# A change to a kernel

A Trainium2 kernel in Tile. Each change is traced through the code before it is run; then its result is given, and at the end why.

## The inputs

From the reference program:

~~~python
D_MODEL = 1024
BATCH = 1
SEQ = 1024
DEPTH = 2
DEC_BATCH = 8
DEC_SEQ = 8
PAST_LEN = 1024
PAGE_SIZE = 128
N_META = 16
N_EVEN = (DEPTH + 1) // 2
N_ODD = DEPTH // 2
D_SSM = D_MODEL // 2
SSM_GROUP = 16
N_SSM_GROUPS = D_SSM // SSM_GROUP
SSM_STATE = 64
HEAD_DIM = 64
N_Q_HEADS = (D_MODEL // 2) // HEAD_DIM
N_KV_HEADS = 2
GQ = N_Q_HEADS // N_KV_HEADS
D_Q = N_Q_HEADS * HEAD_DIM
D_KV = N_KV_HEADS * HEAD_DIM
D_IN_MIX = D_SSM + D_Q + 2 * D_KV
D_OUT_MIX = D_SSM + D_Q
WINDOW = 128
BLOCK = 128
N_BUCKETS = 32
MAX_DISTANCE = 128
CONV_DIM = D_MODEL
CONV_WIDTH = 31
D_FF = 2816
FFN_CONV_WIDTH = 3
EPS = 1e-6
NEG_INF = -1e30
kernel_name = 'hybrid_s5_swa_conformer_decode_step'
_first_inputs = setup_inputs
_narrow_inputs = setup_inputs
~~~

The reference program's inputs, by name, type and shape:

~~~text
x_prompt: float32 [1, 1024, 1024]
x_sample: float32 [8, 8, 1024]
state_ssm_re: float32 [1, 8, 32, 64]
state_ssm_im: float32 [1, 8, 32, 64]
cache_swa_k: float32 [1, 8, 128, 2, 64]
cache_swa_v: float32 [1, 8, 128, 2, 64]
state_conv: float32 [1, 8, 30, 1024]
state_ffn: float32 [2, 8, 2, 2816]
meta_tokens: float32 [16, 1024]
g_mix: float32 [2, 1024]
g_ffn: float32 [2, 1024]
g_final: float32 [1024]
w_in_mix: float32 [1, 1024, 1280]
ssm_lambda_re: float32 [1, 32, 64]
ssm_lambda_im: float32 [1, 32, 64]
ssm_log_step: float32 [1, 32]
ssm_b_re: float32 [1, 32, 64, 16]
ssm_b_im: float32 [1, 32, 64, 16]
ssm_c_re: float32 [1, 32, 16, 64]
ssm_c_im: float32 [1, 32, 16, 64]
ssm_d: float32 [1, 512]
ssm_w_glu: float32 [1, 512, 512]
ssm_b_glu: float32 [1, 512]
rel_bias: float32 [32, 8]
attn_sinks: float32 [1, 8]
w_out_mix: float32 [1, 1024, 1024]
conv_w_pw1: float32 [1, 1024, 2048]
conv_w_dw: float32 [1, 31, 1024]
conv_b_dw: float32 [1, 1024]
conv_ln_g: float32 [1, 1024]
conv_ln_b: float32 [1, 1024]
conv_w_pw2: float32 [1, 1024, 1024]
ffn_w_up: float32 [2, 1024, 5632]
ffn_w_conv: float32 [2, 3, 2816]
ffn_b_conv: float32 [2, 2816]
ffn_w_down: float32 [2, 2816, 1024]
~~~

## The kernel

This version passes the check below. Parts that the changes do not touch are left out, as marked.

~~~python
import math
from contextlib import ExitStack
import numpy as np
import concourse.bass as bass
import concourse.tile as tile
from concourse import mybir
from concourse._compat import with_exitstack
from concourse.masks import make_identity
F32 = mybir.dt.float32
F32R = mybir.dt.float32r
AF = mybir.ActivationFunctionType
OP = mybir.AluOpType
AX = mybir.AxisListType
PSUM = bass.MemoryType.PSUM
DRAM = bass.MemoryType.DRAM
P = 128
D = 1024
KT = D // P
# ... lines 19 to 27 left out
EPS = 1e-6
NEG = -1e30
INMIX = 1280
NK = 138
NKP = 130
GROUPS = (6, 6, 5, 5)
# ... lines 34 to 41 stand in the diff
    def __init__(self, name, n, np_, col0):
        self.name = name
        self.n = n
        self.c = n // 2
        self.np = np_
        self.col0 = col0
        self.toks = [0, 128, 256, 384, n - 128]
class Weights:
# ... lines 50 to 56 left out
    def tiles(self, k):
        for i, (k0, n) in enumerate(self.cuts):
            if k0 <= k < k0 + n and i in self.parts:
                hi, lo = self.parts[i]
                return hi[:, k - k0, :], lo[:, k - k0, :]
# ... lines 62 to 64 left out
class Unit:
    def __init__(self, w, act, s, epi):
        self.w = w
        self.act = act
        self.s = s
        self.epi = epi
def dap(t, off, dims):
    return bass.AP(tensor=t.tensor, offset=t.offset + off, ap=dims)
class Trunk:
    def __init__(self, ctx, tc, a, o, stop=None, dbg=None):
        self.ctx, self.tc, self.nc = ctx, tc, tc.nc
        self.a, self.o = a, o
        self.A = Stream("A", 528, 528, 0)
        self.B = Stream("B", 576, 512, 528)
        self.bg = []
        self.later = []
        self.now = self.nt = 0
        self.dbg = dbg or {}
    def pools(self):
        tc, ctx = self.tc, self.ctx
# ... lines 85 to 92 stand in the diff
        self.act = mk("act")
        self.wraw = mk("wraw", NRAW)
        self.wsp = mk("wsp", NSPL)
        self.tr = mk("tr", NT)
        self.tiny = mk("tiny", 16)
        f = lambda name, shape: self.dram.tile(shape, F32, name=name, tag=name)
        self.uD = f("uD", [512, 8 * NK])
        self.mD = f("mD", [P, 32 * P])
        self.xfD = f("xfD", [P, 2 * 16 * P])
        self.eD = f("eD", [P, 2 * 16 * P])
        self.tD = f("tD", [P, 2 * 16 * 132])
        self.yD = f("yD", [512, 8 * NK])
        self.qD = f("qD", [4, P, 1104])
        self.xbD = f("xbD", [P, KT * 576])
        self.xaD = f("xaD", [P, KT * 528])
        self.bD = f("bD", [8, P, 384])
# ... lines 109 to 115 stand in the diff
    def small(self, shape, name="sm"):
        return self.tiny.tile(shape, F32, tag="s", name=name, padded_shape=[P, 16])
    def bank(self, name="bk"):
        return self.psb.tile([P, 512], F32, tag="b", name=name)
    def xtile(self, s, k):
        return (self.xA if s is self.A else self.xB)[:, k, :]
    def actpair(self, kind, k, n, rows=P):
# ... lines 123 to 132 stand in the diff
            self.later.pop(0)[2]()
    def flush(self):
        while self.later:
            self.tick()
    def split(self, src, hi, lo, scale=None, first=None, then=None):
        nc = self.nc
        def f_hi():
            if scale is None:
# ... lines 141 to 143 left out
        def f_lo():
            if scale is None:
# ... lines 146 to 150 left out
        self.chain(*([first] if first else []), f_hi, f_lo)
    def wblock(self, w2d, r0, nk, c0):
        def dma(raw, k0, n):
            r = r0 + k0 * P
            self.nc.sync.dma_start(raw[:, :n, :], w2d[r:r + n * P, c0:c0 + P].rearrange("(k p) m -> p k m", p=P))
        return Weights(nk, dma)
    def wblock_q(self, j):
        w = self.a["w_in_mix"][0]
        def dma(raw, k0, n):
            for h in range(2):
                c0 = 512 + h * 256 + j * HD
                self.nc.sync.dma_start(raw[:, :n, h * HD:(h + 1) * HD],
                                       w[k0 * P:(k0 + n) * P, c0:c0 + HD].rearrange("(k p) m -> p k m", p=P))
        return Weights(KT, dma)
    def wblock_oattn(self, m):
        w = self.a["w_out_mix"][0]
        def dma(raw, k0, n):
# ... lines 168 to 172 left out
    def plan(self, items):
# ... lines 174 to 176 left out
        for it in items:
            for u in (it.units if isinstance(it, Pair) else [it] if isinstance(it, Unit) else []):
                if u.w is not last:
# ... lines 180 to 182 left out
    def load_to(self, n):
        while self.nl < min(n, len(self.pieces)):
# ... lines 185 to 189 left out
    def split_to(self, n):
        while True:
# ... lines 192 to 201 left out
    def run(self, items):
        for it in items:
            if not isinstance(it, (Unit, Pair)):
# ... lines 205 to 210 left out
    def mm(self, units):
        nc = self.nc
        acts, out = [], []
        for u in units:
            act = u.act() if callable(u.act) else u.act
            while len(act) < u.w.nk:
                self.pump()
                act = u.act() if callable(u.act) else u.act
            acts.append(act)
            out.append(self.psu.tile([P, 2, 512], F32, tag="u", name="pu"))
        nk = units[0].w.nk
        for k in range(nk):
            for u, act, ps in zip(units, acts, out):
                c = u.s.c
                if u.w.tiles(k) is None:
# ... lines 226 to 232 left out
            for u in units if len(units) == 1 else ():
                for i, (k0, n) in enumerate(u.w.cuts):
                    if k == k0 + n - 1:
                        self.split_to(u.w.p0 + i + 1 + NSPL)
            for _ in units:
                self.pump()
        return out
    def pump(self):
        self.tick()
        for ent in list(self.bg):
            ent[2] += 0.5 * ent[1]
            while ent[2] >= 1:
                ent[2] -= 1
                try:
                    next(ent[0])
                except StopIteration:
                    self.bg.remove(ent)
                    break
    def add_bg(self, gen, rate=1.0):
        self.bg.append([gen, rate, 0.0])
    def drain_bg(self):
        while self.bg:
            self.pump()
# ... lines 256 to 259 left out
        V = nc.vector
# ... lines 261 to 270 left out
        ps = self.psu.tile([P, 2, 512], F32, tag="u", name="psum_s")
# ... lines 272 to 278 left out
        ps = self.psu.tile([P, 2, 512], F32, tag="u", name="psum_r")
# ... lines 280 to 290 left out
    def make_h(self, s, R, gcol, kind, k, out):
        hf = self.t_tile(s.n, "hf")
# ... lines 293 to 306 left out
    def norm(self, s, gcol, kind, st, wait=4):
        for _ in range(wait):
# ... lines 309 to 311 left out
        for _ in range(5):
# ... lines 313 to 321 left out
    def epi_res(self, s, m, st=None):
        def epi(ps):
            nc = self.nc
            x = self.xtile(s, m)
            nc.vector.tensor_tensor(x.rearrange("p (a b) -> p a b", a=2), ps[:, :, :s.c],
                                    x.rearrange("p (a b) -> p a b", a=2), op=OP.add)
            if st is not None:
                self.chain(lambda: None, lambda: self.sq_acc(s, m, st))
        return epi
# ... lines 331 to 344 left out
    def load_x(self, s):
        nc, a = self.nc, self.a
        xp, xs, meta = a["x_prompt"][0], a["x_sample"].rearrange("b t d -> (b t) d"), a["meta_tokens"]
        kind = "a" if s is self.A else "y"
# ... lines 349 to 364 left out
    def take_x(self, s, wait):
# ... lines 366 to 390 left out
        for _ in range(wait):
# ... lines 392 to 421 left out
        ps = self.bank("pps")
# ... lines 423 to 457 left out
        V = self.nc.vector
        magic = 12582912.0
        V.tensor_scalar(n, x, 1.0 / math.log(2.0), magic, op0=OP.mult, op1=OP.add)
        V.tensor_scalar(n, n, magic, None, op0=OP.subtract)
# ... lines 462 to 471 left out
        V.tensor_scalar(bits, n, 127.0, 8388608.0, op0=OP.add, op1=OP.mult)
        V.scalar_tensor_tensor(out, q, 1.0, n, op0=OP.add, op1=OP.mult)
# ... lines 474 to 484 left out
        for ri, bn in enumerate(("ssm_b_re", "ssm_b_im")):
# ... lines 486 to 488 left out
        for ri, cnm in enumerate(("ssm_c_re", "ssm_c_im")):
# ... lines 490 to 497 left out
        V, G = nc.vector, nc.gpsimd
# ... lines 499 to 502 left out
        ps = self.bank("psp")
# ... lines 504 to 511 left out
        V.tensor_tensor(th, li, dt, op=OP.mult)
        V.tensor_tensor(den, lr, dt, op=OP.mult)
        magic = 12582912.0
        V.tensor_scalar(nn, th, 1.0 / (2 * math.pi), magic, op0=OP.mult, op1=OP.add)
        V.tensor_scalar(nn, nn, magic, None, op0=OP.subtract)
# ... lines 517 to 531 left out
        V.tensor_tensor(den, lr, lr, op=OP.mult)
        V.tensor_tensor(t2, li, li, op=OP.mult)
        V.tensor_tensor(den, den, t2, op=OP.add)
        V.reciprocal(den, den)
        V.tensor_tensor(ar, dec, cs, op=OP.mult)
        V.tensor_tensor(ai, dec, sn, op=OP.mult)
        yield
        V.tensor_scalar(ar, ar, 1.0, None, op0=OP.subtract)
        V.tensor_tensor(t1, ar, lr, op=OP.mult)
        V.tensor_tensor(t2, ai, li, op=OP.mult)
        V.tensor_tensor(t1, t1, t2, op=OP.add)
        V.tensor_tensor(cre, t1, den, op=OP.mult)
        yield
        V.tensor_tensor(t1, ai, lr, op=OP.mult)
        V.tensor_tensor(t2, ar, li, op=OP.mult)
        V.tensor_tensor(t1, t1, t2, op=OP.subtract)
        V.tensor_tensor(cim, t1, den, op=OP.mult)
        yield
    def s5_rot(self):
# ... lines 551 to 576 left out
        for _ in range(3):
# ... lines 578 to 596 left out
        for j in range(4):
# ... lines 598 to 604 left out
            for ri in range(2):
                nc.gpsimd.dma_start(self.dq(self.tD, ri, j, 132),
                                    tt[:, ri].rearrange("p g q b -> p g (q b)")[:, :, 0:132])
    def dq(self, t, ri, j, n):
        return dap(t, ri * 16 * n + 4 * j * n, [[32 * n, P], [n, 4], [1, n]])
    def s5_prep(self):
        nc = self.nc
        V = nc.vector
# ... lines 613 to 616 left out
        for ri in range(2):
# ... lines 618 to 642 left out
        V.tensor_tensor(self.r8, dec, dec, op=OP.mult)
        V.tensor_tensor(self.r8, self.r8, self.r8, op=OP.mult)
        V.tensor_tensor(self.r8, self.r8, self.r8, op=OP.mult)
        yield
        bb = pp.tile([P, 2, 16, 16], F32, name="bb", tag="bb")
        w1 = self.t_tile(256, "w1").rearrange("p (a b) -> p a b", a=16)
        w2 = self.t_tile(256, "w2").rearrange("p (a b) -> p a b", a=16)
# ... lines 650 to 656 left out
        ps = self.bank("psh")
        self.h0 = sp.tile([P, 2, 8, 16], F32, name="h0", tag="h0")
        for ri in range(2):
            nc.tensor.transpose(ps[:, ri * P:(ri + 1) * P], h0n[:, ri], self.ident)
        nc.scalar.copy(self.h0.rearrange("p a b c -> p (a b c)"), ps[:, :256])
        yield
        for j in range(4):
            g4 = slice(4 * j, 4 * j + 4)
            ee = pp.tile([P, 2, 4, 9, 16], F32, name="ee", tag="ee")
            x1 = self.t_tile(576, "x1").rearrange("p (g m c) -> p g m c", g=4, m=9)
            x2 = self.t_tile(576, "x2").rearrange("p (g m c) -> p g m c", g=4, m=9)
# ... lines 668 to 677 left out
            for ri in range(2):
                nc.sync.dma_start(self.dq(self.eD, ri, j, P), ee[:, ri, :, 1:9, :].rearrange("p g m c -> p g (m c)"))
            yield
            ff = pp.tile([P, 2, 4, 8, 16], F32, name="ff", tag="cn")
            y1 = self.t_tile(512, "y1").rearrange("p (g s c) -> p g s c", g=4, s=8)
            y2 = self.t_tile(512, "y2").rearrange("p (g s c) -> p g s c", g=4, s=8)
# ... lines 684 to 697 left out
            z = self.t_tile(240, "kz")
# ... lines 699 to 703 left out
            for s in range(8):
                nc.sync.dma_start(dap(self.mD, s * 16 * 4096 + 8 * j * P, [[P, 8], [4096, 16], [1, P]]),
                                  z[:, 112 - 16 * s:240 - 16 * s])
            yield
            for ri in range(2):
# ... lines 709 to 712 left out
                xf = self.t_tile(512, "xf")
                nc.scalar.copy(xf, ps)
                nc.sync.dma_start(dap(self.xfD, ri * 16 * P + 4 * j * P, [[32 * P, P], [1, 512]]), xf)
                yield
    def s5_main(self, gA):
        nc = self.nc
        V = nc.vector
        sp = self.s5p
        SA = self.area(self.A)
        SB = self.area(self.B)
        self.xs = sp.tile([P, 2, 16, 8], F32, name="xs", tag="xs")
        self.hf = sp.tile([P, 2, 16], F32, name="hf", tag="hfin")
        us = lambda i: SA[:, 7, :4 * NK] if i % 4 == 3 else SB[:, i % 4, :4 * NK]
        u_ = lambda i: us(i).rearrange("p (g k) -> p g k", g=4)
        xf_ = lambda i: SB[:, 3 + i % 2, :512].rearrange("p (r g q) -> p r g q", r=2, g=2)
        t_ = lambda i: SB[:, 5 + i % 2, :528].rearrange("p (r g n) -> p r g n", r=2, g=2)
        e_ = lambda i: (SB[:, 7] if i % 2 else SA[:, 0])[:, :512].rearrange("p (r g q) -> p r g q", r=2, g=2)
        m_ = lambda i: SA[:, 1 + i % 2, :512].rearrange("p (g q) -> p g q", g=4)
        x_ = lambda i: SA[:, 3 + i % 2, :4 * NKP].rearrange("p (r g k) -> p r g k", r=2, g=2)
        h_ = lambda i: SA[:, 5 + i % 2, :4 * NK].rearrange("p (r g k) -> p r g k", r=2, g=2)
        half = lambda d, i, n: dap(d, 2 * i * n, [[32 * n, P], [16 * n, 2], [1, 2 * n]])
        flat3 = lambda v: v.rearrange("p r g n -> p r (g n)")
        def load1(i):
            for g in range(4):
                nc.sync.dma_start(us(i)[:, g * NK:(g + 1) * NK],
                                  dap(self.uD, (4 * i + g) * 16 * 8 * NK, [[NK, 8], [8 * NK, 16], [1, NK]]))
            nc.sync.dma_start(flat3(xf_(i)), half(self.xfD, i, P))
            nc.sync.dma_start(flat3(t_(i)), half(self.tD, i, 132))
        def load2(i):
            nc.sync.dma_start(SA[:, 1 + i % 2, :512], dap(self.mD, 4 * i * P, [[4096, P], [1, 512]]))
            nc.sync.dma_start(flat3(e_(i)), half(self.eD, i, P))
        def stage1(i):
            u, xf, T, X = u_(i), xf_(i), t_(i), x_(i)
            pr, pi = self.bank("xr"), self.bank("xi")
            for ri, ps in ((0, pr), (1, pi)):
                for gl in range(2):
                    for g2 in range(2):
                        nc.tensor.matmul(ps[g2 * 64:(g2 + 1) * 64, gl * NK:(gl + 1) * NK],
                                         xf[:, ri, gl, g2 * 64:(g2 + 1) * 64], u[:, 2 * gl + g2, :],
                                         start=True, stop=True)
            vr = pr[:, :2 * NK].rearrange("p (g k) -> p g k", g=2)
            vi = pi[:, :2 * NK].rearrange("p (g k) -> p g k", g=2)
            co, si = T[:, 0, :, 1:NKP + 1], T[:, 1, :, 1:NKP + 1]
            t1 = self.t_tile(2 * NKP, "t1").rearrange("p (g k) -> p g k", g=2)
            t2 = self.t_tile(2 * NKP, "t2").rearrange("p (g k) -> p g k", g=2)
            V.tensor_tensor(X[:, 0], vr[:, :, :NKP], co, op=OP.mult)
            V.tensor_tensor(t2, vr[:, :, :NKP], si, op=OP.mult)
            V.tensor_tensor(X[:, 1], vi[:, :, :NKP], co, op=OP.mult)
            V.tensor_tensor(t1, vi[:, :, :NKP], si, op=OP.mult)
            nc.scalar.copy(self.xs[:, 0, 2 * i:2 * i + 2, :], vr[:, :, NKP:NK])
            nc.scalar.copy(self.xs[:, 1, 2 * i:2 * i + 2, :], vi[:, :, NKP:NK])
            V.tensor_tensor(X[:, 1], X[:, 1], t2, op=OP.subtract)
            V.tensor_tensor(X[:, 0], X[:, 0], t1, op=OP.add)
        def stage2(i):
            T, X, H = t_(i), x_(i), h_(i)
            g0 = 2 * i
            for ri in range(2):
                for gl in range(2):
                    V.tensor_tensor_scan(X[:, ri, gl], self.r8[:, g0 + gl:g0 + gl + 1].to_broadcast([P, NKP]),
                                         X[:, ri, gl], 0.0, op0=OP.mult, op1=OP.add)
            t1 = self.t_tile(2 * NKP, "d1").rearrange("p (g k) -> p g k", g=2)
            t2 = self.t_tile(2 * NKP, "d2").rearrange("p (g k) -> p g k", g=2)
            co, si = T[:, 0, :, 1:NKP + 1], T[:, 1, :, 1:NKP + 1]
            hr, hi = H[:, 0, :, 1:NKP + 1], H[:, 1, :, 1:NKP + 1]
            V.memset(H[:, :, :, 0:1], 0.0)
            V.tensor_tensor(hr, co, X[:, 0], op=OP.mult)
            V.tensor_tensor(t2, si, X[:, 0], op=OP.mult)
            V.tensor_tensor(hi, co, X[:, 1], op=OP.mult)
            V.tensor_tensor(t1, si, X[:, 1], op=OP.mult)
            V.tensor_tensor(hi, hi, t2, op=OP.add)
            V.tensor_tensor(hr, hr, t1, op=OP.subtract)
            nc.scalar.copy(self.hf[:, :, g0:g0 + 2], H[:, :, :, NKP])
            for ri in range(2):
                nc.scalar.copy(H[:, ri, :, NKP:NK], self.h0[:, ri, :, g0:g0 + 2].rearrange("p b g -> p g b"))
        def stage3(i, g2, ys):
            u, m1, E, H = u_(i), m_(i), e_(i), h_(i)
            ps = self.bank("yps")
            hs = slice(64 * g2, 64 * g2 + 64)
            for gl in range(2):
                out = ps[:, gl * NK:(gl + 1) * NK]
                nc.tensor.matmul(out, m1[:, 2 * gl + g2, :], u[:, 2 * gl + g2, :], start=True, stop=False)
                nc.tensor.matmul(out, E[hs, 0, gl, :], H[hs, 0, gl, :], start=False, stop=False)
                nc.tensor.matmul(out, E[hs, 1, gl, :], H[hs, 1, gl, :], start=False, stop=True)
            nc.scalar.copy(ys.rearrange("p (l h) k -> p l h k", h=2)[:, :, g2, :],
                           ps[:, :2 * NK].rearrange("p (g k) -> p g k", g=2))
            if g2:
                for g in range(4):
                    nc.gpsimd.dma_start(dap(self.yD, (4 * i + g) * 16 * 8 * NK, [[NK, 8], [8 * NK, 16], [1, NK]]),
                                        ys[:, g, :])
        self.ydone = 0
        load1(0)
        load2(0)
        for _ in range(4):
            yield
        for i in range(10):
            if 1 <= i < 9:
                stage2(i - 1)
                yield
            if i + 1 < 8:
                load1(i + 1)
            if i < 8:
                stage1(i)
                yield
            if i >= 2:
                ys = self.t_tile(4 * NK, "ys").rearrange("p (g k) -> p g k", g=4)
                stage3(i - 2, 0, ys)
                stage3(i - 2, 1, ys)
                yield
            if 1 <= i < 8:
                load2(i)
# ... lines 823 to 828 stand in the diff
        w = self.t_tile(256, "hw").rearrange("p (r b g) -> p r b g", r=2, b=8)
        ab = lambda ri: self.a8[:, ri, :].unsqueeze(1).to_broadcast([P, 8, 16])
        xv = lambda ri: self.xs[:, ri].rearrange("p g b -> p b g")
        h0 = self.h0
        self.cmul(V, hs[:, 0], hs[:, 1], h0[:, 0], h0[:, 1], ab(0), ab(1), w[:, 0], w[:, 1])
        for ri in range(2):
            V.tensor_tensor(hs[:, ri], hs[:, ri], xv(ri), op=OP.add)
        yield
        self.s5_gelu(self.A, 3, "a", 0, gA)
        yield
        ps = self.bank("sps")
        for ri in range(2):
            nc.tensor.transpose(ps[:, ri * P:(ri + 1) * P], hs[:, ri].rearrange("p b g -> p (b g)"), self.ident)
            nc.tensor.transpose(ps[:16, 256 + ri * P:256 + (ri + 1) * P], self.hf[:, ri, :], self.ident)
        so = self.t_tile(512, "so")
        nc.scalar.copy(so[:, :256], ps[:, :256])
        nc.scalar.copy(so[:16, 256:512], ps[:16, 256:512])
# ... lines 846 to 851 stand in the diff
        y = self.t_tile(8 * kk, "yrd").rearrange("p (t k) -> p t k", t=8)
        nc.sync.dma_start(y, dap(self.yD, j * P * 8 * NK + s.col0 // 8, [[8 * NK, P], [NK, 8], [1, kk]]))
        gt = self.t_tile(s.n, "gt")
        nc.scalar.activation(gt.rearrange("p (k t) -> p k t", t=8), y.rearrange("p t k -> p k t"),
                             AF.Gelu_apprx_tanh)
        hi, lo = self.actpair(kind, k0 + j, s.n)
        self.split(gt, hi, lo, then=lambda: out.append((hi, lo)))
    def attn_setup(self):
        nc, a = self.nc, self.a
        ap = self.attn2
        self.bias = ap.tile([P, 8, 256], F32, name="bias", tag="bias")
# ... lines 863 to 867 left out
        rel = self.t_tile(392, "rel")
# ... lines 869 to 871 left out
        nc.sync.dma_start(self.sink, dap(a["attn_sinks"], 0, [[0, P], [1, 8]]))
        for b in range(4):
            for kv in range(2):
                nc.sync.dma_start(self.sink_s[32 * b:32 * b + 32, kv:kv + 1],
                                  dap(a["attn_sinks"], 4 * kv, [[1, 4], [0, 8], [1, 1]]))
# ... lines 877 to 879 left out
        for h in range(8):
# ... lines 881 to 883 left out
            sb = self.t_tile(384, "bsb")
# ... lines 885 to 888 left out
        nc.sync.dma_start(self.bias, dap(self.bD, 127, [[383, P], [P * 384, 8], [1, 256]]))
        for b in range(4):
            for kv in range(2):
                nc.sync.dma_start(self.bias_s[32 * b:32 * b + 32, kv, :],
                                  dap(self.bD, 4 * kv * P * 384 + 127, [[P * 384, 4], [383, 8], [1, 136]]))
    def epi_q(self, s, j):
        def epi(ps):
            self.nq += 1
            t = self.t_tile(s.n, "qst")
            self.nc.scalar.copy(t.rearrange("p (a b) -> p a b", a=2), ps[:, :, :s.c])
            self.nc.sync.dma_start(self.qD[j, :, s.col0:s.col0 + s.n], t)
        return epi
    def epi_k(self, s):
        def epi(ps):
            self.nc.scalar.copy(self.kT[:, s.col0:s.col0 + s.n].rearrange("p (a b) -> p a b", a=2), ps[:, :, :s.c])
        return epi
# ... lines 905 to 912 stand in the diff
        ap = self.attn if s is self.A else self.attn2
        off = 16 if s is self.A else 0
        ps = self.bank("vps")
        for b in range(4):
            nc.tensor.transpose(ps[:, b * P:(b + 1) * P], vt[:, off + b * P:off + (b + 1) * P], self.ident)
        vtok = ap.tile([P, 4, P], F32, name="v" + s.name, tag="v" + s.name)
        nc.scalar.copy(vtok.rearrange("p a b -> p (a b)"), ps)
        if s is self.A:
            self.vA = vtok
            self.vm = ap.tile([P, P], F32, name="vm", tag="vm")
            ps = self.bank("vps2")
            nc.tensor.transpose(ps[:16, :P], vt[:, 0:16], self.ident)
            nc.scalar.copy(self.vm[:16], ps[:16, :P])
        else:
# ... lines 927 to 933 stand in the diff
        mx = self.small([P, 4], "mx")[:nq, :nh]
        V.tensor_reduce(mx, pt, axis=AX.X, op=OP.max)
        nm = self.small([P, 4], "nm")[:nq, :nh]
        V.scalar_tensor_tensor(nm, mx, -1.0, nsink[:nq], op0=OP.mult, op1=OP.min)
        es = self.small([P, 4], "es")[:nq, :nh]
        V.tensor_tensor(es, sink[:nq], nm, op=OP.add)
        sm = self.small([P, 4], "smx")[:nq, :nh]
# ... lines 941 to 945 left out
        V = self.nc.vector
        V.tensor_tensor(sm, sm, es, op=OP.add)
# ... lines 948 to 950 left out
    def attn_blocks(self, tasks, at):
        nc = self.nc
        ap = self.attn2
        V = nc.vector
        todo = [(t, kv) for t in tasks for kv in range(2)]
        qs, live = {}, {}
        def load_q(i):
            if i < len(tasks):
                c0, nq = tasks[i][:2]
                q = ap.tile([P, 4, P], F32, name="qb", tag="qb", bufs=2)[:, :, :nq]
                nc.sync.dma_start(q, dap(self.qD, c0, [[1104, P], [P * 1104, 4], [1, nq]]))
                qs[i] = q
        load_q(0)
        for _ in range(4):
            yield
        n = len(todo)
        for i in range(n + 2):
            if i >= 2:
                (c0, nq, kc0, nk, bcol, vsegs, oc), kv = todo[i - 2]
                d = live[i - 2]
                d["PT"] = []
                for k, (vt, ko, m) in enumerate(vsegs):
                    ps = self.bank("tps")
                    v = ps.rearrange("p (h k) -> p h k", h=4)[:m, :, :nq]
                    for h in range(4):
                        nc.tensor.transpose(v[:, h, :], d["P"][:, h, ko:ko + m], self.ident[:nq, :nq])
                    t = ap.tile([P, 4, P], F32, name="PT", tag="PT", bufs=2)[:m, :, :nq]
                    nc.scalar.copy(t, v)
                    d["PT"].append(t)
# ... lines 980 to 984 left out
            if i < n:
                (c0, nq, kc0, nk, bcol, vsegs, oc), kv = todo[i]
                hs = slice(64 * kv, 64 * kv + 64)
                q = qs[i // 2]
                pt = ap.tile([P, 4, 256], F32, name="P", tag="P", bufs=2)[:nq, :, :nk]
                for pr in range(2):
                    ps = self.bank("sps")
                    v = ps.rearrange("p (h k) -> p h k", h=2)[:nq, :, :nk]
# ... lines 993 to 995 left out
                    h0 = 4 * kv + 2 * pr
                    V.scalar_tensor_tensor(pt[:, 2 * pr:2 * pr + 2, :], v, HD ** -0.5,
                                           self.bias[:nq, h0:h0 + 2, bcol:bcol + nk], op0=OP.mult, op1=OP.add)
# ... lines 999 to 1001 left out
                sm, es = self.softmax_rows(pt, nq, 4, nk, self.sink[:, sl], self.nsink[:, sl])
# ... lines 1003 to 1006 left out
            if i >= 2:
                (c0, nq, kc0, nk, bcol, vsegs, oc), kv = todo[i - 2]
# ... lines 1009 to 1011 left out
                v = ps.rearrange("p (h k) -> p h k", h=4)[hs, :, :nq]
                for k, (vt, ko, m) in enumerate(vsegs):
                    nc.tensor.matmul(v, vt[:m, hs], d["PT"][k], start=(k == 0), stop=(k == len(vsegs) - 1))
                nc.scalar.copy(at[hs, :, oc:oc + nq], v)
                yield
    def attn_A(self, st):
        at = self.attn2.tile([P, 4, 576], F32, name="at", tag="at")
# ... lines 1019 to 1022 left out
        for b in range(1, 4):
            c0 = 16 + b * P
            tasks.append((c0, P, c0 - P, 256, 0, [(vA[:, b - 1], 0, P), (vA[:, b], P, P)], c0))
        yield from self.attn_blocks(tasks, at)
        yield from self.split_at(self.A, st, "a", 4)
    def split_at(self, s, st, kind, k0):
        for j in range(4):
            hi, lo = self.actpair(kind, k0 + j, s.n)
            self.split(st["at"][:, j, :s.n], hi, lo, then=lambda p=(hi, lo): st["atp"].append(p))
            yield
    def attn_B(self, st):
        nc, a = self.nc, self.a
        ap = self.attn2
        SB = self.area(self.B)
        at = self.attn2.tile([P, 4, 576], F32, name="at", tag="at")
        st["at"] = at
        vA, vB, vt = self.vA, self.vB, self.vsT
        nc.sync.dma_start(dap(self.o["swa_v_p"], 0, [[P, P], [1, P]]), vB[:, 3])
        tasks = []
        for b in range(4):
            c0 = 528 + b * P
            tasks.append((c0, P, c0 - P, 256, 0, [(vA[:, 3] if b == 0 else vB[:, b - 1], 0, P), (vB[:, b], P, P)],
                          b * P))
        yield from self.attn_blocks(tasks, at)
        ps = self.bank("kps")
# ... lines 1048 to 1050 left out
        so = self.t_tile(384, "so")
        nc.scalar.copy(so[:, :P], ps[:, :P])
        nc.scalar.copy(so[:64, P:384], ps[:64, P:384])
        nc.sync.dma_start(dap(self.o["swa_k_p"], 0, [[P, P], [1, P]]), so[:, :P])
        for nm, cch, c0 in (("swa_k_s", "cache_swa_k", P), ("swa_v_s", "cache_swa_v", 2 * P)):
            nc.sync.dma_start(dap(self.o[nm], 120 * P, [[P * P, 8], [P, 8], [1, P]]), so[:64, c0:c0 + P])
            nc.sync.dma_start(dap(self.o[nm], 0, [[P * P, 8], [1, 120 * P]]),
                              dap(a[cch], 8 * P, [[P * P, 8], [1, 120 * P]]))
        q = ap.tile([P, 4, P], F32, name="qb", tag="qb", bufs=2)[:, :, :64]
        nc.sync.dma_start(q, dap(self.qD, 1040, [[1104, P], [P * 1104, 4], [1, 64]]))
        kcs, vcs = [], []
        for grp in range(2):
            kc = SB[:, 2 * grp, :512].rearrange("p (b d) -> p b d", b=4)
            vc = SB[:, 2 * grp + 1, :512].rearrange("p (b d) -> p b d", b=4)
            nc.sync.dma_start(kc, dap(a["cache_swa_k"], grp * 4 * P * P, [[P, P], [P * P, 4], [1, P]]))
            nc.sync.dma_start(vc, dap(a["cache_swa_v"], grp * 4 * P * P, [[P, P], [P * P, 4], [1, P]]))
# ... lines 1067 to 1096 left out
            pt = ap.tile([P, 4, 256], F32, name="P", tag="P", bufs=2).rearrange("p a b -> p (a b)")[:, :272]
# ... lines 1098 to 1136 left out
    def epi_u(self, s, j):
        def epi(ps):
            nc = self.nc
            kk = s.n // 8
            self.nu += 1
            us = self.t_tile(s.n, "us").rearrange("p (s k) -> p s k", s=8)
# ... lines 1143 to 1161 left out
    def ffn(self, layer, s, h, st):
# ... lines 1163 to 1166 left out
        g0 = 0
# ... lines 1168 to 1237 left out
        for _ in range(8):
            yield
        ps = self.bank("fps")
# ... lines 1241 to 1247 left out
        for _ in range(3):
            yield
        ps = self.bank("fps")
# ... lines 1251 to 1260 left out
    def pw1(self, s, h, st):
        w = self.a["conv_w_pw1"][0]
        items = []
# ... lines 1264 to 1307 left out
        for _ in range(8):
# ... lines 1309 to 1319 left out
    def store_cstate(self):
        nc = self.nc
        cs = self.cst
        for _ in range(8):
# ... lines 1324 to 1331 left out
        for q in range(4):
            ps = self.bank("cps")
            nc.tensor.transpose(ps[:, :P], cs[:, 240 + q * P:240 + (q + 1) * P], self.ident)
            so = self.t_tile(P, "cso")
            nc.scalar.copy(so, ps[:, :P])
            for b in range(2):
                nc.sync.dma_start(dap(self.o["conv_s"], ((2 * q + b) * 30 + 22) * D, [[P, 64], [1, P]]),
                                  so[64 * b:64 * b + 64])
            yield
    def conv_bg(self, s, st, per=1):
        nc = self.nc
        V = nc.vector
# ... lines 1344 to 1346 left out
        for j in range(KT):
            while self.gl_ready <= j:
# ... lines 1349 to 1355 left out
            if s is self.B:
# ... lines 1357 to 1359 left out
            for i in range(30):
                V.scalar_tensor_tensor(acc, gl[:, i:i + npp], w(i), acc, op0=OP.mult, op1=OP.add)
                if s is self.B:
# ... lines 1363 to 1366 left out
        V.tensor_tensor(acc, cv[0], cv[1], op=OP.add)
# ... lines 1368 to 1370 left out
        for _ in range(3):
            yield
        mus = []
        for ch in range(2):
            ps = self.bank("mu")
            nc.tensor.matmul(ps[:, :s.c], self.onesm, acc[:, ch * s.c:(ch + 1) * s.c], start=True, stop=True)
            mus.append(ps[:, :s.c])
        for j in range(KT):
# ... lines 1379 to 1384 left out
            else:
                sq = self.t_tile(s.n, "csq")
                self.chain(lambda: None, lambda q=sq, z=cv[j]: nc.scalar.activation(q, z, AF.Square),
                           lambda q=sq: V.tensor_tensor(acc, acc, q, op=OP.add))
            yield
        for _ in range(4):
# ... lines 1391 to 1393 left out
        for _ in range(5):
# ... lines 1395 to 1402 left out
        while "go" not in st:
            yield
        self.flush()
        for j in range(KT):
            hi, lo = self.actpair("a", j, s.n)
            self.split(cv[j], hi, lo, then=lambda p=(hi, lo): st["zp"].append(p))
# ... lines 1409 to 1413 left out
    def swish(self, s, z, rs, j):
        nc = self.nc
        th = self.t_tile(s.n, "zth")
# ... lines 1417 to 1419 left out
        self.chain(lambda: nc.vector.tensor_tensor(z, z, rs, op=OP.mult), act, lambda: None,
                   lambda: nc.vector.scalar_tensor_tensor(z, th, 1.0, z, op0=OP.add, op1=OP.mult))
    def final_out(self, s, st, fast=False):
# ... lines 1423 to 1431 left out
        for t, off in enumerate(s.toks):
            ot = self.cpool.tile([P, D], F32, tag="ot", name="ot", bufs=2)
            for hf in range(2):
                ps = self.bank("ops")
                for kk in range(4):
                    nc.tensor.transpose(ps[:, kk * P:(kk + 1) * P], self.xtile(s, 4 * hf + kk)[:, off:off + P],
                                        self.ident)
                if hf:
# ... lines 1440 to 1444 left out
            if s is self.A:
# ... lines 1446 to 1451 left out
    def build(self):
        nc, a, tc = self.nc, self.a, self.tc
        A, B = self.A, self.B
        self.pools()
        self.ctx.enter_context(tc.manual_schedule())
        items = []
        add = items.append
        bg = lambda g, r: (lambda: self.add_bg(g(), r))
        self.h0A, self.h0B = [], []
        win = a["w_in_mix"][0]
        w2 = a["conv_w_pw2"][0]
        wg = a["ssm_w_glu"][0]
# ... lines 1464 to 1470 stand in the diff
                yield
            self.prep.release()
            self.attn2 = tc.alloc_tile_pool(name="attn2", bufs=1, reuse_waits="tile")
            self.add_bg(self.s5_main(gA), R5)
            yield from self.attn_setup()
            while self.nq < 4:
                yield
            self.add_bg(self.attn_A(atA), RT)
            yield
        def start():
            self.s5p = self.right("s5p")
            self.prep = self.right("prep")
            self.attn = tc.alloc_tile_pool(name="attn", bufs=1, reuse_waits="tile")
# ... lines 1484 to 1487 left out
            self.load_x(A)
# ... lines 1489 to 1491 left out
            for i, _ in enumerate(self.take_x(A, 1)):
# ... lines 1493 to 1497 left out
            for _ in p1:
                pass
            self.s5_rot()
            self.load_x(B)
            self.add_bg(self.take_x(B, 4), 2)
            self.add_bg(mixers(), 1.5)
        add(start)
        def in_units(s, h):
            us = [Unit(self.wblock(win, 0, KT, j * P), h, s, self.epi_u(s, j)) for j in range(4)]
            ks = [Unit(self.wblock(win, 0, KT, 1024), h, s, self.epi_k(s)),
                  Unit(self.wblock(win, 0, KT, 1152), h, s, self.epi_v(s))]
            return us, ks + [Unit(self.wblock_q(j), h, s, self.epi_q(s, j)) for j in range(4)]
        uA, kA = in_units(A, lambda: self.h0A)
        uB, kB = in_units(B, lambda: self.h0B)
        items += [Pair(uA[0], uA[1])] + uA[2:] + kA[:2] + uB + kA[2:]
        items += kB
        def gelu_b():
            for j in range(4):
                while self.ydone <= j:
                    yield
                self.s5_gelu(B, j, "y", 4, gB)
                yield
        add(bg(gelu_b, 1))
        nstA, nstB = {}, {}
# ... lines 1522 to 1528 stand in the diff
        add(free_s5)
        for m in range(KT):
# ... lines 1531 to 1541 stand in the diff
        add(start_attn_b)
        pA, pB = {}, {}
        ups, tail = self.ffn(0, A, (lambda: nstA["h"]), pA)
        items += ups
        add(self.drain_bg)
        items += tail[:2]
        def after_attn():
            for _ in self.split_at(B, atB, "a", 0):
                self.tick()
            self.reload(B)
# ... lines 1552 to 1557 left out
            self.add_bg(self.load_fstate(0), 1)
        add(after_attn)
        items += tail[2:]
        obs = [Unit(self.wblock_oattn(m), (lambda: atB["atp"]), B, self.epi_res(B, m, pB)) for m in range(KT)]
        add(lambda: self.start_norm(A, "g_mix", KT, "y", pA))
        items += obs
        cA, cB = {}, {}
        def start_conv(s, st, rate):
            self.spill(s)
            st["zp"] = []
            self.add_bg(self.conv_bg(s, st), rate)
        add(lambda: [None for _ in self.conv_prepare(A)])
        pw = self.pw1(A, (lambda: pA["h"]), cA)
        add(lambda: self.start_norm(B, "g_ffn", 0, "a", pB))
        items += pw[:2] + [lambda: start_conv(A, cA, RA)] + pw[2:]
        qA, qB = {}, {}
        ups, tail = self.ffn(0, B, (lambda: pB["h"]), qB)
        items += ups
        items += [lambda: cA.update(go=1)] + tail[:2] + [lambda: self.add_bg(self.store_fstate(0), 1)] + tail[2:]
        p2 = [Unit(self.wblock(w2, 0, KT, m * P), (lambda: cA["zp"]), A, self.epi_res(A, m, qA)) for m in range(KT)]
        add(lambda: self.start_norm(B, "g_mix", KT, "y", qB))
        add(lambda: self.add_bg(self.conv_prepare(B), 1))
        items += p2
        pw = self.pw1(B, (lambda: qB["h"]), cB)
        add(lambda: self.start_norm(A, "g_ffn", KT, "a", qA))
        items += pw[:2] + [lambda: start_conv(B, cB, RB)] + pw[2:]
        add(lambda: self.add_bg(self.store_cstate(), 1))
        rA, rB = {}, {}
        ups, tail = self.ffn(1, A, (lambda: qA["h"]), rA)
        items += ups
        items += [lambda: cB.update(go=1)] + tail[:4]
        add(lambda: self.add_bg(self.load_fstate(1), 1))
        items += [Unit(self.wblock(w2, 0, KT, m * P), (lambda: cB["zp"]), B, self.epi_res(B, m, rB))
                  for m in range(KT)]
        add(lambda: self.start_norm(B, "g_ffn", KT, "a", rB))
        items += tail[4:]
        add(lambda: self.add_bg(self.final_out(A, rA), 0.25))
        zB = {}
        ups, tail = self.ffn(1, B, (lambda: rB["h"]), zB)
        items += ups
        items += tail[:2] + [lambda: self.add_bg(self.store_fstate(1), 1)] + tail[2:]
        self.plan(items)
        self.run(items)
        self.flush()
        for _ in self.final_out(B, zB, fast=True):
# ... lines 1603 to 1605 left out
def tile_hybrid_trunk(ctx: ExitStack, tc: tile.TileContext, a: dict, o: dict):
    Trunk(ctx, tc, a, o).build()
# ... lines 1608 to 1627 left out
def kernel(**inputs):
# ... lines 1629 to 1634 left out
    for name, v in src.items():
        arrays[f"in_{name}"] = v
        a[name] = nc.dram_tensor(f"in_{name}", v.shape, mybir.dt.from_np(v.dtype), kind="ExternalInput").ap()
    for name, shape in _OUTS:
        o[name] = nc.dram_tensor(f"out_{name}", shape, F32, kind="ExternalOutput").ap()
# ... lines 1640 to 1642 left out
    return tuple(r.results[0][f"out_{name}"] for name, _ in _OUTS)
~~~

## The check

Each version is built for the chip and then run in the instruction-level simulator with its race detector on. The run must end, and the outputs must be finite and agree with the reference within bounds. A version can fail by a data race, a semaphore race, a deadlock, NaN or inf, wrong values, a read of memory that it has not written, or a refusal by the build. The simulator fills memory that was never written with NaN and refuses most reads of bytes that still belong to an earlier tile. Tile gives a tile its slot at its first write; tiles of one tag take their slots in the order in which the code first writes them, while other ready work may be reordered; a deadlock over slots is found when the kernel is built. The race detector takes semaphore waits and drains, with what follows from them, as order. Queue order serves between TensorE's matmuls and transposes, except in the row-tile case below; on another engine it does not order a compute instruction's write after an earlier compute instruction's read, whatever the distance. It also counts as data races, when nothing orders them, two engines on one PSUM bank and 32-partition quadrant, reads included; two matmuls from different row tiles of one tiling mode into one bank and quadrant; and two Pool instructions in which different Q7 cores both read or both write the same 16 partitions, the cores being counted from each operand's start partition. A wait on an engine's compute instruction covers its earlier compute instructions. Most reads of SBUF or PSUM bytes last written under another tensor's name are refused, padding included.

## Change 1, to the kernel above

~~~diff
--- before.py
+++ after.py
@@ -34,8 +34,9 @@
 NRAW = 4
 NSPL = 5
 NT = 5
+NB = 2
 R5 = 1.0
-RT = 1.0
+RT = 1.5
 RA = 1.0
 RB = 1.0
 class Stream:
@@ -85,8 +86,8 @@
         mk = lambda name, bufs=1, **k: ctx.enter_context(
             tc.tile_pool(name=name, bufs=bufs, reuse_waits="tile", **k))
         self.dram = ctx.enter_context(tc.tile_pool(name="dram", bufs=1, space=DRAM))
-        self.psu = ctx.enter_context(tc.tile_pool(name="psu", bufs=3, space=PSUM))
-        self.psb = ctx.enter_context(tc.tile_pool(name="psb", bufs=2, space=PSUM))
+        self.psu = ctx.enter_context(tc.tile_pool(name="psu", bufs=2, space=PSUM))
+        self.psb = ctx.enter_context(tc.tile_pool(name="psb", bufs=4, space=PSUM))
         self.const = mk("const")
         self.xa = mk("xa")
         self.xb = mk("xb")
@@ -109,7 +110,7 @@
     def right(self, name, bufs=1):
         return self.tc.alloc_tile_pool(name=name, bufs=bufs, side="right", reuse_waits="tile")
     def t_tile(self, cols=600, name="tt"):
-        while self.later and self.nt - self.later[0][1] > NT - 3:
+        while self.later and self.nt - min(x[1] for x in self.later) > NT - 3:
             self.tick()
         self.nt += 1
         return self.tr.tile([P, 600], F32, tag="t", name=name)[:, :cols]
@@ -123,10 +124,11 @@
         hi = self.act.tile([P, 576], F32R, tag=f"{kind}{k}h", name=f"{kind}{k}h")
         lo = self.act.tile([P, 576], F32R, tag=f"{kind}{k}l", name=f"{kind}{k}l")
         return hi[:, :n], lo[:, :n]
-    def chain(self, *stages):
+    def chain(self, *stages, mark=None):
+        mark = self.nt if mark is None else mark
         stages[0]()
         if len(stages) > 1:
-            self.later.append((self.now + 1, self.nt, lambda: self.chain(*stages[1:])))
+            self.later.append((self.now + 1, mark, lambda: self.chain(*stages[1:], mark=mark)))
     def tick(self):
         self.now += 1
         while self.later and self.later[0][0] <= self.now:
@@ -823,6 +825,8 @@
             if i >= 2:
                 self.ydone = (i - 1) // 2
             if i in (4, 6, 8):
+                while self.nq < 4:
+                    yield
                 self.s5_gelu(self.A, i // 2 - 2, "a", 0, gA)
                 yield
         hs = self.t_tile(256, "hs").rearrange("p (r b g) -> p r b g", r=2, b=8)
@@ -846,6 +850,7 @@
         for ri, (ps_, pp_) in enumerate((("ssm_re_s", "ssm_re_p"), ("ssm_im_s", "ssm_im_p"))):
             nc.sync.dma_start(dap(self.o[ps_], 0, [[P, P], [1, P]]), so[:, ri * P:(ri + 1) * P])
             nc.sync.dma_start(dap(self.o[pp_], 0, [[P, 16], [1, P]]), so[:16, 256 + ri * P:256 + (ri + 1) * P])
+        self.s5done = 1
     def s5_gelu(self, s, j, kind, k0, out):
         nc = self.nc
         kk = s.n // 8
@@ -905,8 +910,8 @@
     def epi_v(self, s):
         def epi(ps):
             t = self.t_tile(s.n, "vst")
-            self.nc.scalar.copy(t.rearrange("p (a b) -> p a b", a=2), ps[:, :, :s.c])
-            self.add_bg(self.v_rows(s, t), 1)
+            self.chain(lambda: self.nc.scalar.copy(t.rearrange("p (a b) -> p a b", a=2), ps[:, :, :s.c]),
+                       lambda: None, lambda: self.v_rows(s, t))
         return epi
     def v_rows(self, s, vt):
         nc = self.nc
@@ -927,7 +932,6 @@
             self.vB = vtok
             self.vsT = ap.tile([P, 64], F32, name="vsT", tag="vsT")
             nc.scalar.copy(self.vsT, vt[:, 512:576])
-        yield
     def softmax_rows(self, pt, nq, nh, nk, sink, nsink):
         nc = self.nc
         V = nc.vector
@@ -1464,7 +1468,7 @@
         wo = a["w_out_mix"][0]
         atA, atB = {"atp": []}, {"atp": []}
         gA, gB, yaA, yaB = [], [], [], []
-        self.nu = self.nq = 0
+        self.nu = self.nq = self.s5done = 0
         def mixers():
             yield from self.s5_prep()
             while self.nu < 8:
@@ -1522,7 +1526,8 @@
         for m in range(4):
             add(Unit(self.wblock(wg, 0, 4, m * P), gA, A, self.epi_glu(A, m, gA, "y", 0, yaA)))
         def free_s5():
-            self.drain_bg()
+            while not self.s5done:
+                self.pump()
             self.s5p.release()
             self.reload(A)
             self.reload(B)
@@ -1531,11 +1536,12 @@
             add(Unit(self.wblock(wo, 0, 4, m * P), yaA, A, self.epi_res(A, m)))
         for m in range(4):
             add(Unit(self.wblock(wg, 0, 4, m * P), gB, B, self.epi_glu(B, m, gB, "y", 0, yaB)))
+        yaBu = [Unit(self.wblock(wo, 0, 4, m * P), yaB, B, self.epi_res(B, m)) for m in range(KT)]
+        items += yaBu[:NB]
         for m in range(KT):
             add(Unit(self.wblock_oattn(m), (lambda: atA["atp"]), A, self.epi_res(A, m, nstA)))
-        yaBu = [Unit(self.wblock(wo, 0, 4, m * P), yaB, B, self.epi_res(B, m)) for m in range(KT)]
         add(lambda: self.start_norm(A, "g_ffn", 0, "a", nstA))
-        items += yaBu
+        items += yaBu[NB:]
         def start_attn_b():
             self.spill(B)
             self.add_bg(self.attn_B(atB), 0.7)
~~~

### Trace

1. Hunks in order.
- `NB = 2`, `RT = 1.5`: count of `yaBu` units moved; pump rate of `attn_A`.
- `psu` bufs 3→2 (tag "u", [P,2,512] fp32); `psb` bufs 2→4 (tag "b", [P,512]).
- `t_tile`: forced ticking uses the oldest mark in `self.later` (tag "t", NT = 5 slots).
- `chain`: the mark stays the `nt` of the first stage.
- `s5_main`: waits for `nq >= 4` before `s5_gelu(A, ..., "a", 0, gA)` (tags a0..a2 h/l).
- `s5done = 1` at the end of `s5_main`.
- `epi_v`: `v_rows` becomes the third stage of a chain; its `yield` goes, so it is a plain function (tag "t" vst, bank "vps").
- `s5done` initialised to 0.
- `free_s5`: pumps until `s5done` instead of draining all background generators.
- `yaBu[0:2]` (tags y0..y3, xB) move before the `wblock_oattn` units of A.

2. PSUM space. Before: 3×2 + 2×1 = 8 banks. After: 2×2 + 4×1 = 8 banks. The Trainium skill, "PSUM — Partial Sum Buffer", gives 8 banks of 2 KiB per partition. It fits exactly.

3. Do two "u" slots deadlock? `mm` takes one `pu` per unit; `Pair(uA[0], uA[1])` holds both slots. Each is freed by its epilogue, a ScalarE or VectorE read of `ps`. The next first writes of tag "u" are the next unit's matmul, `psum_s` and `psum_r`. A cycle needs a tile whose last reader is emitted after the writer two allocations later. In `mm` the `pu` tile is named before `self.pump()`, but its slot comes at the first matmul. A norm pumped during the k loop of unit n takes `psum_s` while `pu_n` is live: 2 live, which fits. If `psum_s` and `psum_r` are both written inside one unit's k loop, `psum_r` needs the slot of `psum_s` (or of `pu_n`). The readers of `psum_s` (lines 272 to 278) stand before the `psum_r` allocation, so that slot frees first when these are one straight routine. When `run` calls the epilogue (at once or deferred past the next unit's start), and whether `R` stays in PSUM during `make_h`, lies in lines 205 to 210 and 280 to 321, which are left out. With a deferred epilogue, `pu_{n-1}`, `pu_n` and `psum_s` would be three live tiles; the printed lines do not decide this.

4. `psb` at 4 slots only loosens reuse: `xr`/`xi`, `mus` (2 live) and `tps`/`sps` had enough with 2. Each tile keeps a whole bank of its own, so no new shared bank arises.

5. `chain` and `t_tile`. Does the loop in `t_tile` end? Each `tick` raises `now` and runs entries due; a chain of s stages is gone after s−1 ticks. With a fixed mark, a chain begun at nt = m is finished once nt − m > 2, before allocation m+4. This is stricter than before, where each stage renewed its mark. Re-entry: a stage that calls `t_tile` ticks inside `tick`; the entry is popped first (`self.later.pop(0)[2]()`), so nothing runs twice. The list stays ordered by due time, since `now` only grows.

6. `epi_v`. Stage 0 writes `vst` by `scalar.copy` from `ps`; tick 1 runs the empty stage, tick 2 runs `v_rows`. `vst` has mark m and is read by the transposes at the latest before allocation m+4, so its "t" slot has no reader behind its next writer. `v_rows` calls no `t_tile`. Who reads `self.vA`, `self.vm`? `attn_A`, started after `nq >= 4`, and for `vA` also `attn_B`, later. `kA[1]` (V) is followed by four `uB` units and four q units, 8 pumps each, so both are set by then. `vB`, `vsT` are read in `attn_B`, far later. The `vps` bank is written and evacuated inside one call: closed.

7. The new `nq` wait. `s5_main` at i = 4 yields until the four q epilogues of A have run. Those units read `h0A`; `nq` does not depend on `s5_main`, so the wait ends. In the units order `uB`, `kA[2:]`, `kB`, the fourth increment is the last unit of A on `h0A`, so the writes of a0..a2 come after those readers in emission order. `gelu_b` is added behind `kB`, and so behind the four q units of A, so this wait does not stop it. No "t" tile is held over it: `ys` of i−2 is already stored.

8. `free_s5` without a full drain. `s5done` is set after the last printed use of `s5p` tiles (`xs`, `hf`, `h0`) and of areas SA and SB. `reload(A)` and `reload(B)` then overwrite those areas by DMA; Tile orders them after the readers through the slots of tags `xA`, `xB`. What may still run: `attn_A`, `gelu_b`. Printed `attn_blocks` and `split_at` touch `attn2` tiles, `kT`, `vA`, `qD` and a4..a7, not the areas (only `attn_B` uses SB). `gelu_b` reads `yD` and writes y4..y7. The glu units of A precede `free_s5` and need `len(gA) >= 4`; the fourth comes from `s5_gelu(self.A, 3, ...)` near the end of `s5_main`, so few pumps remain to `s5done`. A pending split of gelu uses only "t" and act tags.

9. Consumers of the undrained work. `mm` pumps `while len(act) < u.w.nk`, so the glu units of B wait for `gB` and the oattn units of A wait for `atA["atp"]`, which fills only at the end of `attn_A`. `pump` ticks each time, so the `then` callbacks arrive. `attn_B` rewrites tag "at" after the oattn units of A, hence after `split_at` has read it. `attn_A` now interleaves with `wo` and glu units: it uses tag "b", "s" and its own P/PT/qb slots, the units use "u" and "t". RT = 1.5 gives 0.75 steps per pump; in attention the order of steps among themselves is unchanged.

10. Moved `yaBu[0:2]`. They read `yaB` (y0..y3), written by the four glu epilogues of B just before; `mm` waits for 4 entries. `epi_res(B, 0)` and `(B, 1)` add into `xB[:, 0]`, `xB[:, 1]`, written by `reload(B)` in `free_s5`. Tags y0..y3 of `yaA` were read by the `wo` units of A before. `start_norm(A, "g_ffn", 0, "a")` keeps its place after the oattn units; `spill(B)` follows `yaBu[2:]`, so all 8 blocks get the term once. Weight pieces are planned from `items`, so the new order carries over.

11. Weighing. Space is exact at 8 banks; the chain, V and `nq` hunks close on printed lines; the undrained work is held by the length wait in `mm`. The open place is the cut of `psu` to 2 slots, where a slot deadlock at build could arise through code left out; nothing printed shows three live "u" tiles. The riskiest new access is `reload` into the areas while `attn_A` still runs, closed by `while not self.s5done: self.pump()` and by `attn_blocks` using no area. The forecast is a pass, with deadlock as the main alternative.

Verdict before the run: it passes the check (chance of passing: 60 in 100).

### Result

The version deadlocked.

~~~text
DeadlockException: Deadlock detected!
Tile psum_r_968 (needed by I-969, InstMatmult from kernel.py::286) is waiting for a slot of tag 'u' of pool 'psu' (bufs=2); all of that tag's slots are held by pu_699, pu_700.
If the tiles on a line above must be live at the same time, raise bufs= for their tag or give some of them another tag.
  line 1646, in kernel: with tile.TileContext(nc) as tc:
~~~

## Trying a fix

The message says that `psum_r_968` waits for a slot of tag 'u' in pool 'psu' with bufs=2, while `pu_699` and `pu_700` hold both. Adjacent numbers fit one call of `mm` on a pair, such as `Pair(uA[0], uA[1])`: it names two `pu` tiles, writes both at k = 0 and pumps inside the k loop, before it returns them for their epilogues. A norm pumped there, likely that of `take_x(B, 4)`, needs a third tile, so its matmul waits for readers emitted behind it. The line that set this off is `bufs=2` of `psu`. One repair is to supply three two-bank slots, for any pair beside a norm. Eight banks leave two for `psb`. Then `stage1` had better not tick while it holds `xr` and `xi`, because `v_rows` now takes a bank inside a tick.

~~~diff
--- before.py
+++ after.py
@@ -87,6 +87,6 @@
             tc.tile_pool(name=name, bufs=bufs, reuse_waits="tile", **k))
         self.dram = ctx.enter_context(tc.tile_pool(name="dram", bufs=1, space=DRAM))
-        self.psu = ctx.enter_context(tc.tile_pool(name="psu", bufs=2, space=PSUM))
-        self.psb = ctx.enter_context(tc.tile_pool(name="psb", bufs=4, space=PSUM))
+        self.psu = ctx.enter_context(tc.tile_pool(name="psu", bufs=3, space=PSUM))
+        self.psb = ctx.enter_context(tc.tile_pool(name="psb", bufs=2, space=PSUM))
         self.const = mk("const")
         self.xa = mk("xa")
@@ -746,4 +746,6 @@
         def stage1(i):
             u, xf, T, X = u_(i), xf_(i), t_(i), x_(i)
+            t1 = self.t_tile(2 * NKP, "t1").rearrange("p (g k) -> p g k", g=2)
+            t2 = self.t_tile(2 * NKP, "t2").rearrange("p (g k) -> p g k", g=2)
             pr, pi = self.bank("xr"), self.bank("xi")
             for ri, ps in ((0, pr), (1, pi)):
@@ -756,6 +758,4 @@
             vi = pi[:, :2 * NK].rearrange("p (g k) -> p g k", g=2)
             co, si = T[:, 0, :, 1:NKP + 1], T[:, 1, :, 1:NKP + 1]
-            t1 = self.t_tile(2 * NKP, "t1").rearrange("p (g k) -> p g k", g=2)
-            t2 = self.t_tile(2 * NKP, "t2").rearrange("p (g k) -> p g k", g=2)
             V.tensor_tensor(X[:, 0], vr[:, :, :NKP], co, op=OP.mult)
             V.tensor_tensor(t2, vr[:, :, :NKP], si, op=OP.mult)
~~~

Three "u" slots hold a pair and one norm tile, as in the version that passed, and 3×2 + 2×1 is 8 banks. `stage1` now does its ticking before it takes its two banks, so `v_rows` finds a free one there. What remains is the new overlap of `attn_A` with the units after `free_s5`, and the other places that tick while a bank is held; the printed ones hold a single bank. A second fault hidden behind the deadlock is the main risk. Chance of passing: 76 in 100.

The patched version passed the check.

The run confirms that three "u" slots with two "b" slots build and pass, though not on a chip. The patch cures the fault for the check and gives up the wider `psb`; the `stage1` move was not tested alone. Naming `take_x(B, 4)`, and pairs beyond the printed one, guesses at left-out lines. The forecast's "hold a single bank" is too strong: `conv_bg` keeps two banks in `mus`, whose readers stand in left-out lines, and `self.t_tile(s.n, "csq")` may tick beside them. No printed chain stage takes a bank at that point, so no fault is shown there.

## Why change 1 failed

A tile needs a free slot of its tag at its first write, and a slot comes free only after the last use of the tile in it; the message applies that rule. Before the change `bufs=3` protected the same lines: two slots for the pair and one for a norm tile pumped inside the k loop (2 + 1 = 3).

On a chip. The build stops while the instructions are being ordered, so no program exists and nothing reaches a chip.

The trace in hindsight. Step 3 went wrong. It noted that "`Pair(uA[0], uA[1])` holds both slots", then counted the pumped norm against one unit only: "takes `psum_s` while `pu_n` is live: 2 live, which fits". It assumed without checking that no background "u" tile is written during a `Pair`.

The printed code held these pieces, though not the call that leads from `take_x` to `psum_r`:
- `mm` allocates a `pu` for every unit and calls `self.pump()` twice per k for a pair.
- `psum_s` and `psum_r` carry `tag="u"`.
- `start` ends by adding `take_x(B, 4)` at rate 2 and `mixers()` at rate 1.5, and the pair is the next item.

Step 3 looked for a third tile in `psum_s` with `psum_r`, in a deferred epilogue and in `R` kept in PSUM, not in a norm tile beside a `Pair`. Step 11's "nothing printed shows three live "u" tiles" closed the open risk on absence, though it ranked a deadlock second.

Step 4's "had enough with 2" also left out that `v_rows` now takes a bank inside a tick, while `stage1` could tick in `t_tile` with `xr` and `xi` held. No run showed a deadlock there; the patched version takes `t1` and `t2` first.

To carry over. When a change lowers `bufs` for a tag, count live tiles at the worst point: all tiles held by a multi-unit loop, plus any tile of that tag that background work pumped inside the loop may first write.
